# A change to a kernel

A Trainium2 kernel in Tile. Each change is traced through the code before it is run; then its result is given, and at the end why.

## The inputs

From the reference program:

~~~python
D_MODEL = 2048
BATCH = 1
SEQ = 256
DEPTH = 1
ATTN_WIDTH = D_MODEL // 2
RWKV_WIDTH = D_MODEL - ATTN_WIDTH
ATTN_HEAD_DIM = 64
ATTN_HEADS = ATTN_WIDTH // (2 * ATTN_HEAD_DIM)
RWKV_HEAD_SIZE = 64
RWKV_HEADS = RWKV_WIDTH // RWKV_HEAD_SIZE
DECAY_LORA = 64
ICLR_LORA = 64
GATE_LORA = 160
D_FF = 5632
Q_BLOCK = 128
LN_EPS = 1e-5
ATTN_NORM_EPS = 1e-5
GN_EPS = 64e-5
ATTN_COLS = 3 * ATTN_WIDTH
RWKV_COLS = 3 * RWKV_WIDTH + DECAY_LORA + ICLR_LORA + GATE_LORA
IN_COLS = ATTN_COLS + RWKV_COLS
kernel_name = "hymba_diffattn_rwkv7_macaron_deepnorm"
~~~

The reference program's inputs, by name, type and shape:

~~~text
x: float32 [1, 256, 2048]
ffn1_w_gate: float32 [1, 2048, 5632]
ffn1_w_up: float32 [1, 2048, 5632]
ffn1_w_down: float32 [1, 5632, 2048]
ln1_g: float32 [1, 2048]
ln1_b: float32 [1, 2048]
w_in: float32 [1, 2048, 6432]
lambda_q1: float32 [1, 64]
lambda_k1: float32 [1, 64]
lambda_q2: float32 [1, 64]
lambda_k2: float32 [1, 64]
attn_norm_g: float32 [1, 128]
rwkv_mu: float32 [1, 3360]
rwkv_w0: float32 [1, 1024]
rwkv_w2: float32 [1, 64, 1024]
rwkv_a0: float32 [1, 1024]
rwkv_a2: float32 [1, 64, 1024]
rwkv_g2: float32 [1, 160, 1024]
rwkv_k_k: float32 [1, 1024]
rwkv_k_a: float32 [1, 1024]
rwkv_r_k: float32 [1, 16, 64]
rwkv_gn_g: float32 [1, 1024]
rwkv_gn_b: float32 [1, 1024]
w_out: float32 [1, 2048, 2048]
ln2_g: float32 [1, 2048]
ln2_b: float32 [1, 2048]
ffn2_w_gate: float32 [1, 2048, 5632]
ffn2_w_up: float32 [1, 2048, 5632]
ffn2_w_down: float32 [1, 5632, 2048]
ln3_g: float32 [1, 2048]
ln3_b: float32 [1, 2048]
~~~

## The kernel

This version passes the check below. Parts that the changes do not touch are left out, as marked.

~~~python
import math
from contextlib import ExitStack
import numpy as np
import concourse.bass as bass
import concourse.tile as tile
from concourse import mybir
from concourse.masks import make_identity
F32 = mybir.dt.float32
F32R = mybir.dt.float32r
AF = mybir.ActivationFunctionType
ALU = mybir.AluOpType
AX = mybir.AxisListType
P = 128
D = 2048
S = 256
DFF = 5632
NB = 512
AW = 1024
NH = 8
ALPHA = 2.0 ** 0.25
LN_EPS = 1e-5
ATTN_EPS = 1e-5
GN_EPS = 64e-5
LAMBDA_INIT = 0.8 - 0.6 * math.exp(-0.3 * 0)
LDEC = math.exp(-0.5)
SCALE = 64 ** -0.5
LAG = {"ffn": 4, "mix": 2}
NW = {"ffn": 7, "mix": 5}
NRAW = 3
BANKS = {"tr": ("at", 2), "sm": ("sm", 3), "at": ("at", 2)}
BG = 1.6
AT = 0.5
def build(tc, A, out):
    nc = tc.nc
    ctx = ExitStack()
    cp = ctx.enter_context(tc.tile_pool(name="cp", bufs=1))
    sp = ctx.enter_context(tc.tile_pool(name="sp", bufs=2))
    hp = ctx.enter_context(tc.tile_pool(name="hp", bufs=1))
    xp = ctx.enter_context(tc.tile_pool(name="xp", bufs=1))
    wp = ctx.enter_context(tc.tile_pool(name="wp", bufs=1))
    dp = ctx.enter_context(tc.tile_pool(name="dp", bufs=1, space=bass.MemoryType.DRAM))
    pa = ctx.enter_context(tc.tile_pool(name="pa", bufs=3, space=bass.MemoryType.PSUM))
    hp.tile([P, 4 * (S + 2)], F32, tag="H3", name="h3")
    HT = {"lw": "H0", "T1": "H1", "T2": "H2", "k": "H4"}
    uid = [0]
    def nm(s):
        uid[0] += 1
        return f"{s}_{uid[0]}"
    V, SC, G, T = nc.vector, nc.scalar, nc.gpsimd, nc.tensor
    ident = cp.tile([P, P], F32, tag="ident", name="ident")
    make_identity(nc, ident)
    neghalf = cp.tile([P, 1], F32, tag="neghalf", name="neghalf")
    V.memset(neghalf, -0.5)
    xs = [dp.tile([P, D], F32, tag=f"xs{t}", name=f"xs{t}") for t in range(2)]
    xT = {}
    tr_bank = []
    def transpose_split(src, tt, q, store, on_dve=False):
        tr = tr_bank[-1]()
        for j in range(4):
            T.transpose(tr[:, j, :], src[:, j * P:(j + 1) * P], ident)
        split(tr, store, tt, q, on_dve)
    def split(src, store, tt, q, on_dve=False):
        hi = xp.tile([P, 4, P], F32R, tag=f"xh{tt}{q}", name=nm("xh"))
        lo = xp.tile([P, 4, P], F32R, tag=f"xl{tt}{q}", name=nm("xl"))
        (V.tensor_copy if on_dve else SC.copy)(out=hi, in_=src)
        V.tensor_tensor(out=lo, in0=src, in1=hi.bitcast(F32), op=ALU.subtract)
        store[(tt, q)] = (hi, lo)
    def x_lhs(tt, k):
        hi, lo = xT[(tt, k // 4)]
        return hi[:, k % 4, :], lo[:, k % 4, :]
    class Stream:
        def __init__(self):
            self.pend = []
            self.acc = {}
            self.bg = []
            self.credit = {}
            self.hooks = {}
            self.step = 0
            self.slot = 0
        def phase(self, name, pool):
            assert not self.pend
            self.name, self.pool, self.slot = name, pool, 0
        def mm(self, st, tt):
            blk, ki, n, wh, wl = st
            if ki == 0:
                self.acc[tt] = pa.tile([P, NB], F32, tag="acc", name=nm("acc"))
# ... lines 87 to 97 left out
        def block(self, src, c0, w, ks, lhs, done):
            blk = dict(ks=ks, w=w, lhs=lhs, done=done)
            for ki in range(0, len(ks), 2):
                for f in self.hooks.get(self.step, ()):
                    f()
                self.step += 1
                n = 2
                r0 = ks[ki][0]
                raw = wp.tile([P, n, NB], F32, tag="raw", name=nm("raw"), bufs=NRAW)
                pool = wp if self.slot < NW["mix"] else self.pool
                wh, wl = (pool.tile([P, n, NB], F32R, tag=f"{t}{self.slot}", name=nm(t)) for t in ("wh", "wl"))
                self.slot = (self.slot + 1) % NW[self.name]
                g = 1 if self.step == 1 else n
                for k in range(0, n, g):
                    c = slice(k, k + g)
                    nc.sync.dma_start(out=raw[:, c, :w], in_=src[(r0 + k) * P:(r0 + k + g) * P, c0:c0 + w].rearrange("(k p) n -> p k n", p=P))
                for k in range(0, n, g):
                    c = slice(k, k + g)
                    SC.copy(out=wh[:, c, :w], in_=raw[:, c, :w])
                    V.tensor_tensor(out=wl[:, c, :w], in0=raw[:, c, :w], in1=wh[:, c, :w].bitcast(F32), op=ALU.subtract)
                st = (blk, ki, n, wh, wl)
                self.mm(st, 0)
                self.pend.append(st)
                if len(self.pend) > max(0, min(LAG[self.name], self.step // 4 - 1)):
                    self.mm(self.pend.pop(0), 1)
                self.run_bg()
        def flush(self):
            while self.pend:
                self.mm(self.pend.pop(0), 1)
        def spawn(self, gen, rate):
            self.bg.append(gen)
            self.credit[gen] = [0.0, rate]
# ... lines 130 to 142 left out
        def advance(self, g):
            try:
                return next(g) is not None
            except StopIteration:
                self.bg.remove(g)
                return True
        def drain(self, gens):
            while any(g in self.bg for g in gens):
                if not any([self.advance(g) for g in gens if g in self.bg]):
                    assert any([self.advance(g) for g in self.bg if g not in gens])
    stream = Stream()
    KX = [(k, k) for k in range(16)]
    def ln_tail(tt, y, st, gt, bt, last):
        mv = sp.tile([P, 2], F32, tag="mv", name=nm("mv"))
        V.bn_aggr(out=mv, in_=st)
        ve = sp.tile([P, 1], F32, tag="ve", name=nm("ve"))
        V.tensor_scalar(out=ve, in0=mv[:, 1:2], scalar1=LN_EPS, scalar2=None, op0=ALU.add)
        rs = sp.tile([P, 1], F32, tag="rs", name=nm("rs"))
# ... lines 161 to 171 left out
    def load_gb(pool, g, b, tg, tb, after=None):
        gt = (hp if tg == "J1" else pool).tile([P, D], F32, tag=tg, name=nm("lng"))
        bt = pool.tile([P, D], F32, tag=tb, name=nm("lnb"))
        if after is not None:
            G.tensor_copy(out=gt[:, 0:1], in_=after)
            G.tensor_copy(out=bt[:, 0:1], in_=after)
        nc.gpsimd.dma_start(out=gt, in_=g.to_broadcast([P, D]))
        nc.gpsimd.dma_start(out=bt, in_=b.to_broadcast([P, D]))
        return gt, bt
    def ffn(fp, wg, wu, wd, lg, lb, res, last, extra=None):
        y = [fp.tile([P, D], F32, tag=f"y{t}", name=nm("y")) for t in range(2)]
        st = [sp.tile([P, 4, 6], F32, tag=f"st{t}", name=nm("st"), bufs=1) for t in range(2)]
        gb = []
        j0 = 0
        for half, nj in enumerate((6, 5)):
            hT = {}
            sg = {}
            def gate_done(tt, acc):
                s = fp.tile([P, NB], F32, tag="sg", name=nm("sg"), bufs=2)
                SC.activation(out=s, in_=acc, func=AF.Silu)
                sg[tt] = s
            def up_done(tt, acc, j):
                h = fp.tile([P, NB], F32, tag="h", name=nm("h"), bufs=2)
# ... lines 195 to 198 left out
                if j < 3:
                    if tt == 0:
                        hT[j] = hp.tile([P, 4, 4, P], F32R, tag=f"J{j}", name=nm("hh"))
                    hi, lo = hT[j][:, 2 * tt], hT[j][:, 2 * tt + 1]
                else:
                    n = 3 * tt + j - 3
                    o = 8 if n == 3 else 0
                    hl = hp.tile([P, o + 8 * P], F32R, tag=f"H{n}", name=nm("hh"))
# ... lines 207 to 214 left out
            def h_lhs(tt, k, hT=hT):
                hi, lo = hT[(tt, k // 4)]
                return hi[:, k % 4, :], lo[:, k % 4, :]
# ... lines 218 to 221 left out
            def down_done(tt, acc, n, half=half, hT=hT):
                c = slice(n * NB, (n + 1) * NB)
                if half == 0:
                    rc = fp.tile([P, NB], F32, tag="rc", name=nm("rc"), bufs=2)
                    G.tensor_copy(out=rc[:, 0:1], in_=hT[(0, 0)][0][:, 0, 0:1].bitcast(F32))
                    nc.scalar.dma_start(out=rc, in_=res[tt][:, c])
                    V.scalar_tensor_tensor(out=y[tt][:, c], in0=rc, scalar=ALPHA, in1=acc, op0=ALU.mult, op1=ALU.add)
                else:
                    V.tensor_tensor(out=y[tt][:, c], in0=y[tt][:, c], in1=acc, op=ALU.add)
                    V.bn_stats(out=st[tt][:, n, :], in_=y[tt][:, c])
                    if n == 3:
                        ln_tail(tt, [y[tt][:, i * NB:(i + 1) * NB] for i in range(4)], st[tt], gb[0], gb[1], last)
# ... lines 234 to 237 left out
    def mixer_consts(fp, after):
        sc = sp.tile([P, 1], F32, tag="sc", name="sc", bufs=1)
        with tc.issue_after(G.tensor_copy(out=sc, in_=after).ins):
            return mixer_tables(fp)
    def mixer_tables(fp):
        c = {}
        vr = fp.tile([96, P], F32, tag="vr", name="vr")
        V.memset(vr, 0.0)
        def rows(r, ap):
            n = ap.shape[-1] // P
            nc.gpsimd.dma_start(out=vr[r:r + n, :], in_=ap.rearrange("(r c) -> r c", c=P))
# ... lines 249 to 260 left out
        vB = cp.tile([P, 96], F32, tag="vB", name="vB")
        V.tensor_copy(out=vB, in_=vt[:, 0, :96])
        om = cp.tile([P, 83], F32, tag="om", name="om")
        V.tensor_scalar(out=om, in0=vB[:, 0:83], scalar1=-1.0, scalar2=1.0, op0=ALU.mult, op1=ALU.add)
        c["om"] = om
        ge = cp.tile([P, 1], F32, tag="ge", name="ge")
        V.memset(ge, GN_EPS)
        c["ge"] = ge
        ng = cp.tile([P, 1], F32, tag="ng", name="ng")
        V.tensor_scalar(out=ng, in0=vB[:, 83:84], scalar1=1.0 - LAMBDA_INIT, scalar2=None, op0=ALU.mult)
        for k in ("maskq", "bones", "dist", "smask"):
            a = A[k]
            c[k] = cp.tile(list(a.shape), F32, tag=k, name=k)
            nc.gpsimd.dma_start(out=c[k], in_=a)
        lq = fp.tile([P, 4, 64], F32, tag="lq", name="lq")
        for i, k in enumerate(("lambda_q1", "lambda_k1", "lambda_q2", "lambda_k2")):
            nc.gpsimd.dma_start(out=lq[:, i, :], in_=A[k].to_broadcast([P, 64]))
        lp = fp.tile([P, 2, 64], F32, tag="lp", name="lp")
        V.tensor_tensor(out=lp, in0=lq[:, 0:4:2, :], in1=lq[:, 1:4:2, :], op=ALU.mult)
        ls = cp.tile([P, 2], F32, tag="ls", name="ls")
        V.tensor_reduce(out=ls, in_=lp, axis=AX.X, op=ALU.add)
        c["ls"] = ls
        c["vB"], c["ng"] = vB, ng
        return c
    def mix(mp, pq, C):
        vB, om = C["vB"], C["om"]
        def bank(tag, shape=(P, NB)):
            return pq.tile(list(shape), F32, tag=BANKS[tag][0], name=nm(tag), bufs=BANKS[tag][1])
        w_in = A["w_in"][0]
        R0 = 3 * AW
        lora = {}
        ones = {}
        neglam = cp.tile([P, 1], F32, tag="neglam", name="neglam")
        le = cp.tile([P, 2], F32, tag="le", name="le")
        SC.activation(out=le, in_=C["ls"], func=AF.Exp)
        V.tensor_tensor(out=neglam, in0=le[:, 1:2], in1=le[:, 0:1], op=ALU.subtract)
        V.tensor_scalar(out=neglam, in0=neglam, scalar1=-LAMBDA_INIT, scalar2=None, op0=ALU.add)
        def chan_major(acc, tt, widths, dst):
            tot = sum(widths)
            tm = mp.tile([P, NB], F32, tag="tm", name=nm("tm"), bufs=2)
            SC.copy(out=tm[:, :tot], in_=acc[:, :tot])
            tr = bank("tr", (P, 4, P))
            o = 0
            for i, w in enumerate(widths):
                T.transpose(tr[:w, i, :], tm[:, o:o + w], ident)
                o += w
            dst(tr)
        def shift(praw, i, mi, dst, n=P):
            df = mp.tile([P, S], F32, tag="itmp", name=nm("df"))
            SC.activation(out=df[:n], in_=praw[:n, i, 0:S], func=AF.Copy, scale=vB[:n, mi:mi + 1])
            x1 = praw[:n, i, 1:S + 1]
            d = df[:n]
            if len(dst.shape) == 3:
                x1 = x1.rearrange("p (c t) -> p c t", c=4)
                d = d.rearrange("p (c t) -> p c t", c=4)
            V.scalar_tensor_tensor(out=dst, in0=x1, scalar=om[:n, mi:mi + 1], in1=d, op0=ALU.mult, op1=ALU.add)
        def lora_done(tt, acc):
            if tt == 0:
                pr = hp.tile([P, 4, S + 1], F32, tag="J1", name=nm("praw"))
                V.memset(pr[:, :, 0:1], 0.0)
                lora["raw"] = pr
            pr = lora["raw"]
            def dst(tr):
                c = slice(1 + tt * P, 1 + (tt + 1) * P)
                V.tensor_copy(out=pr[:, 0:2, c], in_=tr[:, 0:2, :])
                V.tensor_copy(out=pr[0:32, 2, c], in_=tr[0:32, 2, :])
            chan_major(acc, tt, [P, P, 32], dst)
            if tt == 1:
                tw = mp.tile([P, S], F32, tag="tw", name="tw")
                g1 = mp.tile([P, S], F32, tag="gs1", name="gs1")
                g2 = mp.tile([32, S], F32, tag="gs2", name="gs2")
                shift(pr, 0, 80, tw)
                shift(pr, 1, 81, g1)
                shift(pr, 2, 82, g2, 32)
                SC.activation(out=tw[0:64], in_=tw[0:64], func=AF.Tanh)
                SC.activation(out=g1, in_=g1, func=AF.Sigmoid)
                SC.activation(out=g2, in_=g2, func=AF.Sigmoid)
                lora.update(tw=tw, g1=g1, g2=g2)
        stream.block(w_in, R0 + 3072, 288, KX, x_lhs, lora_done)
        res = {}
        qq = hp.tile([P, 2, 4, S], F32, tag="J2", name="qq")
        Qt = mp.tile([P, 16 * S], F32, tag="Q", name="Q")
        Q = Qt.rearrange("p (a c e t) -> p a c e t", a=4, c=4, e=2)
        class Group:
            def __init__(self, g):
                self.AR = (hp, mp)[g].tile([P, 4, 4, 2, 64], F32, tag=("J0", "ARd")[g], name=nm("AR"))
                self.BK = mp.tile([P, 4, 4, 3, 64], F32, tag=("BKc", "BKd")[g], name=nm("BK"))
                self.vp = mp.tile([P, 4, 64 + S], F32, tag=("vv", "vvd")[g], name=nm("vv"))
                self.vv = self.vp[:, :, 64:]
                V.memset(self.vp[:, :, 0:64], 0.0)
                self.al, self.rh = self.AR[:, :, :, 0, :], self.AR[:, :, :, 1, :]
                self.be, self.ka, self.av = (self.BK[:, :, :, i, :] for i in range(3))
                self.tl = hp.tile([P, 4, S], F32, tag=HT["T2"], name=nm("tl")) if g == 0 else mp.tile([P, 4, S], F32, tag="tl", name=nm("tl"))
                self.cum = hp.tile([P, 4, S], F32, tag=HT["T1"], name=nm("cum")) if g == 0 else qq[:, 1]
        def rwkv_cols(g, prev=None):
            gr = Group(g)
            st = {"prev": prev, "group": gr}
            if prev is not None:
                prev["next"] = st
            st["gen"] = rwkv_group(g, st)
            stream.spawn(st["gen"], BG)
            def done(tt, acc, i):
                if tt == 0:
                    pr = hp.tile([P, 4, S + 1], F32, tag="J1" if g == 0 and i == 2 else "H3", name=nm("praw"))
                    V.memset(pr[:, :, 0:1], 0.0)
                    st["raw"] = pr
                pr = st["raw"]
                chan_major(acc, tt, [P] * 4, lambda tr: SC.copy(out=pr[:, :, 1 + tt * P:1 + (tt + 1) * P], in_=tr))
                if tt == 1:
                    for p in range(4):
                        d = (gr.rh[:, p], gr.ka[:, p], gr.vv[:, p, :])[i]
                        shift(pr, p, 8 * i + 4 * g + p, d)
                    st["rkv"[i]] = True
                    if i == 2:
                        st["gen2"] = rwkv_values(g, st)
                        stream.spawn(st["gen2"], BG)
            for i in (1, 0, 2):
                stream.block(w_in, R0 + i * AW + g * NB, NB, KX, x_lhs, lambda tt, acc, i=i: done(tt, acc, i))
            return st
        def col(i, g, p):
            k = 24 + 8 * i + 4 * g + p
            return vB[:, k:k + 1]
        def v4(t):
            return t.rearrange("p a (c t) -> p a c t", c=4)
        def t4(tag):
            return hp.tile([P, 4, S], F32, tag=HT[tag], name=nm(tag))
        def merge(x):
            return x.rearrange("p a c t -> p (a c) t")
        def rwkv_values(g, st):
            prev = st["prev"]
            while "rk" not in st or (prev is not None and "chain" not in prev):
                yield None
            vp, vv, rk = st["group"].vp, st["group"].vv, st["rk"]
            SV = hp.tile([P, 4, 4, 2, 64], F32, tag="J1", name=nm("SV"))
            st["SV"] = SV
            for p in range(4):
                ps = bank("sm", (P, 4, P))
                for c in range(4):
                    T.transpose(ps[:, c, :], vp[:, p, c * 64:c * 64 + P], ident)
                SC.copy(out=SV[64:128, p, :, 0, :], in_=ps[64:128, :, 0:64])
                SC.copy(out=SV[0:64, p, 0:3, 1, :], in_=ps[0:64, 1:4, 64:128])
                yield 0.3
            ps = bank("sm", (P, 4, P))
            for p in range(4):
                T.transpose(ps[0:64, p, :], vv[:, p, 192:256], ident)
            SC.copy(out=SV[0:64, :, 3, 1, :], in_=ps[0:64, :, 64:128])
            yield 0.3
            for hf in range(2):
                ps = bank("sm", (P, 2, S))
                for p in range(2):
                    T.matmul(ps[:, p, :], C["bones"], rk[:, 2 * hf + p, :], start=True, stop=True)
                V.tensor_tensor(out=vv[:, 2 * hf:2 * hf + 2, :], in0=ps, in1=vv[:, 2 * hf:2 * hf + 2, :], op=ALU.mult)
                yield 0.6
            st["values"] = True
        def rwkv_group(g, st):
            prev, gr = st["prev"], st["group"]
            AR, BK, vv, al, rh, be, ka, av, tl, cum = gr.AR, gr.BK, gr.vv, gr.al, gr.rh, gr.be, gr.ka, gr.av, gr.tl, gr.cum
            wa = cum.rearrange("p a s -> p (a s)")[:, 0:NB]
            nc.scalar.dma_start(out=wa[0:64, :], in_=A["rwkv_w2"][0, :, g * NB:(g + 1) * NB])
            nc.scalar.dma_start(out=wa[64:128, :], in_=A["rwkv_a2"][0, :, g * NB:(g + 1) * NB])
            while "tw" not in lora:
                yield None
            for hf in range(2):
                pw = bank("sm", (P, 2, S))
                pl = bank("sm", (P, 2, S))
                for i in range(2):
                    c0 = (2 * hf + i) * P
                    T.matmul(pw[:, i, :], wa[0:64, c0:c0 + P], lora["tw"][0:64], start=True, stop=True)
                    T.matmul(pl[:, i, :], wa[64:128, c0:c0 + P], lora["tw"][64:128], start=True, stop=True)
                for i in range(2):
                    p = 2 * hf + i
                    SC.activation(out=tl[:, p, :], in_=pw[:, i, :], func=AF.Sigmoid, bias=col(0, g, p))
                    SC.activation(out=av[:, p], in_=pl[:, i, :].rearrange("p (c t) -> p c t", c=4), func=AF.Sigmoid, bias=col(1, g, p))
                yield 0.6
            for p in range(4):
                V.tensor_tensor_scan(out=cum[:, p, :], data0=C["smask"], data1=tl[:, p, :], initial=0.0, op0=ALU.mult, op1=ALU.add)
            yield 1.3
            while "k" not in st:
                yield None
            for p in range(4):
                V.tensor_scalar(out=al[:, p], in0=ka[:, p], scalar1=col(2, g, p), scalar2=-1.0, op0=ALU.mult, op1=ALU.mult)
            SC.activation(out=v4(tl), in_=al, func=AF.Square)
            for p in range(4):
                V.tensor_scalar(out=be[:, p], in0=av[:, p], scalar1=-1.0, scalar2=col(3, g, p), op0=ALU.add, op1=ALU.mult)
            yield 1.0
            for hf in range(2):
                ps = bank("sm", (P, 2, S))
                for p in range(2):
                    T.matmul(ps[:, p, :], C["bones"], tl[:, 2 * hf + p, :], start=True, stop=True)
                V.tensor_scalar(out=tl[:, 2 * hf:2 * hf + 2, :], in0=ps, scalar1=1e-24, scalar2=None, op0=ALU.max)
                yield 0.6
            SC.activation(out=tl, in_=tl, func=AF.Ln)
            SC.activation(out=tl, in_=tl, func=AF.Exp, scale=-0.5)
            V.scalar_tensor_tensor(out=merge(ka), in0=merge(be), scalar=1.0, in1=merge(ka), op0=ALU.add, op1=ALU.mult)
            yield 1.1
            V.tensor_tensor(out=merge(al), in0=merge(al), in1=merge(v4(tl)), op=ALU.mult)
            yield 1.1
            SC.activation(out=tl, in_=cum, func=AF.Exp, scale=LDEC)
            SC.activation(out=cum, in_=cum, func=AF.Exp, scale=-LDEC)
            V.scalar_tensor_tensor(out=merge(av), in0=merge(av), scalar=-1.0, in1=merge(al), op0=ALU.mult, op1=ALU.mult)
            yield 1.1
            V.tensor_tensor(out=merge(ka), in0=merge(ka), in1=merge(v4(tl)), op=ALU.mult)
            yield 1.1
            V.tensor_tensor(out=merge(be[0:64]), in0=merge(av[0:64]), in1=merge(v4(tl)[0:64]), op=ALU.mult)
            V.tensor_tensor(out=merge(av[64:128]), in0=merge(av[64:128]), in1=merge(v4(tl)[64:128]), op=ALU.mult)
            yield 2.2
            PC = mp.tile([P, 4, 4], F32, tag="PC", name=nm("PC"), bufs=2)
# ... lines 468 to 471 left out
                yield None
            V.tensor_tensor(out=merge(rh), in0=merge(rh), in1=merge(v4(cum)), op=ALU.mult)
            yield 1.1
            while prev is not None and "chain" not in prev:
                yield None
            for p in range(4):
                pe = [bank("sm", (P, 4, P)) for e in range(2)]
                for c in range(4):
                    for e in range(2):
                        r = slice(64 * e, 64 * e + 64)
                        T.matmul(pe[e][:, c, :], BK[r, p, c, e:e + 2].rearrange("p a t -> p (a t)"),
                                 AR[r, p, c].rearrange("p a t -> p (a t)"), start=True, stop=True)
                for e in range(2):
                    V.tensor_tensor(out=Q[:, p, :, e, :], in0=pe[e], in1=C["maskq"][:, None, :].to_broadcast([P, 4, P]), op=ALU.mult)
                yield 1.2
            rk = t4("lw")
            for p in range(4):
                V.scalar_tensor_tensor(out=v4(rk)[:, p], in0=rh[:, p], scalar=col(4, g, p), in1=ka[:, p], op0=ALU.mult, op1=ALU.mult)
            st["rk"] = rk
            yield 1.5
            dU = dp.tile([64, 32, 32], F32, tag="dU", name=nm("dU"))
            dY = dp.tile([64, 32, 32], F32, tag="dY", name=nm("dY"))
            dYT = dp.tile([32, 32, 32], F32, tag="dYT", name=nm("dYT"))
            quad = [(d, e, slice(64 * e + 32 * d, 64 * e + 32 * d + 32), slice(32 * d, 32 * d + 32),
                     slice(32 * d + 16 * e, 32 * d + 16 * e + 16)) for d in range(2) for e in range(2)]
            for d, e, rr, cc, uu in quad:
                nc.scalar.dma_start(out=dU[uu].rearrange("u s t -> s u t"),
                                    in_=Q[rr, :, :, e, cc].rearrange("p a c t -> p (a c) t"))
            U = hp.tile([64, 32, 32], F32, tag=HT["T1"], name=nm("U"))
            nc.scalar.dma_start(out=U, in_=dU)
            Y = hp.tile([64, 32, 32], F32, tag=HT["T2"], name=nm("Y"))
# ... lines 503 to 505 left out
            for j in range(31, 0, -1):
                tmp = mp.tile([64, 256], F32, tag="Rs", name=nm("itmp"))
                tv = tmp[:, 0:j * (32 - j)].rearrange("p (a b) -> p a b", a=j)
                V.tensor_tensor(out=tv, in0=U[:, 0:j, j:j + 1].to_broadcast([64, j, 32 - j]),
                                in1=Y[:, j:j + 1, j:32].to_broadcast([64, j, 32 - j]), op=ALU.mult)
                V.tensor_tensor(out=Y[:, 0:j, j:32], in0=Y[:, 0:j, j:32], in1=tv, op=ALU.add)
                if j % 2 == 0:
                    yield 1.5
            V.tensor_copy(out=U, in_=Y.rearrange("p a b -> p b a"))
            nc.scalar.dma_start(out=dY, in_=Y)
            nc.scalar.dma_start(out=dYT, in_=U[0:32])
            while "values" not in st:
                yield None
            SV = st["SV"]
            TT = hp.tile([P, 16, 64], F32, tag=HT["lw"], name=nm("TT"))
# ... lines 521 to 523 left out
            YT = hp.tile([P, 16, 32], F32, tag=HT["T1"], name=nm("YT"))
            PT = hp.tile([P, 16, 32], F32, tag=HT["T2"], name=nm("PT"))
# ... lines 526 to 528 left out
            Qf = Q.rearrange("p a c e t -> p (a c) e t")
            ps = bank("sm", (P, 16, 32))
            for u in range(16):
                for e in range(2):
                    a, b = 64 * e, 64 * e + 32
                    T.matmul(ps[b:b + 32, u, :], Qf[a:a + 32, u, e, 32:64], YT[a:a + 32, u, :], start=True, stop=True)
            V.tensor_copy(out=PT[32:64], in_=ps[32:64])
            SC.copy(out=PT[96:128], in_=ps[96:128])
            yield 0.6
            for e in range(2):
                r = slice(64 * e, 64 * e + 64)
                SC.copy(out=Qf[r, :, e, 0:64], in_=merge(al)[r])
            ps = bank("sm", (P, 16, 32))
            for u in range(16):
                for e in range(2):
                    a, b = 64 * e, 64 * e + 32
                    T.matmul(ps[a:a + 32, u, :], PT[b:b + 32, u, :], TT[b:b + 32, u, 32:64], start=True, stop=True)
            V.tensor_copy(out=TT[0:32, :, 32:64], in_=ps[0:32])
            SC.copy(out=TT[64:96, :, 32:64], in_=ps[64:96])
            yield 0.6
            BT = [hp.tile([P, 8, 2, 64], F32, tag=HT[f"T{i + 1}"], name=nm("BT")) for i in range(2)]
            for h in range(2):
                for e in range(2):
                    r = slice(64 * e, 64 * e + 64)
                    ps = bank("sm", (P, 8, 64))
                    for i in range(8):
                        T.transpose(ps[:, i, :], BK[r, 2 * h + i // 4, i % 4, e:e + 2].rearrange("p a t -> p (a t)"), ident[r, r])
                    SC.copy(out=BT[h][:, :, e, :], in_=ps)
                yield 0.6
            st["cols"] = True
            Yc = be
            St = None
            halves = [slice(0, 64), slice(64, 128)]
            for c in range(4):
                ps = bank("sm", (P, 4, 64))
                for p in range(4):
                    for e in range(2):
                        k = halves[1 - e] if c == 0 else slice(0, P)
                        T.matmul(ps[halves[e], p, :], Q[k, p, c, e, 0:64], SV[k, p, c, e, :], start=True, stop=True)
                Rs = mp.tile([P, 4, 64], F32, tag="Rs", name=nm("Rs"))
                V.tensor_copy(out=Rs, in_=ps)
                yield 2.0
                ps = bank("sm", (P, 4, 64))
                for p in range(4):
                    for e in range(2):
                        r = halves[e]
                        T.matmul(ps[r, p, :], TT[r, 4 * p + c, :], Rs[r, p, :], start=True, stop=True)
                V.tensor_copy(out=SV[0:64, :, c, 0, :], in_=ps[0:64])
                SC.copy(out=SV[64:128, :, c, 1, :], in_=ps[64:128])
                yield 2.0
                if c < 3:
                    ps = bank("sm", (P, 4, 64))
                    for p in range(4):
                        for e in range(2):
                            T.matmul(ps[halves[e], p, :], BT[p // 2][:, 4 * (p % 2) + c, e, :], SV[:, p, c, e, :], start=True, stop=True)
                    Sn = mp.tile([P, 4, 64], F32, tag="St", name=nm("St"), bufs=2)
                    pcb = PC[:, :, c:c + 1].to_broadcast([P, 4, 64])
                    src = ps
                    if c > 0:
                        V.tensor_tensor(out=Sn, in0=ps, in1=St, op=ALU.add)
                        src = Sn
                    for e in range(2):
                        r = halves[e]
                        V.tensor_tensor(out=SV[r, :, c + 1, e, :], in0=src[r], in1=pcb[r], op=ALU.mult)
                    V.tensor_tensor(out=Sn, in0=src, in1=pcb, op=ALU.mult)
                    yield 2.0
                ps = bank("sm", (P, 4, 64))
                first = [True, True]
                for p in range(4):
                    for e in range(2):
                        r = halves[e]
                        T.matmul(ps[r, p, :], SV[:, p, c, e, :], Q[:, p, c, e, 64:128], start=first[e], stop=(c == 0), skip_group_check=True)
                        first[e] = False
                if c > 0:
                    for p in range(4):
                        for e in range(2):
                            r = halves[e]
                            T.matmul(ps[r, p, :], St[r, p, :], AR[r, p, c, 1, :], start=False, stop=True, skip_group_check=True)
                SC.copy(out=Yc[:, :, c, :], in_=ps)
                if c < 3:
                    St = Sn
                yield 2.0
            st["chain"] = True
            gt = (hp, mp)[g].tile([P, 2, NB], F32, tag=("J0", "ARd")[g], name=nm("g2"))
            g2a, g2b = gt[:, 0, :], gt[0:32, 1, :]
            nc.scalar.dma_start(out=g2a, in_=A["rwkv_g2"][0, 0:128, g * NB:(g + 1) * NB])
            nc.scalar.dma_start(out=g2b, in_=A["rwkv_g2"][0, 128:160, g * NB:(g + 1) * NB])
            for hf in range(2):
                h2 = slice(2 * hf, 2 * hf + 2)
                ps = bank("sm", (P, 2, S))
                for p in range(2):
                    T.matmul(ps[:, p, :], C["bones"], Yc[:, 2 * hf + p], start=True, stop=True)
                V.scalar_tensor_tensor(out=merge(Yc[:, h2]), in0=merge(v4(ps)), scalar=-1.0 / 64, in1=merge(Yc[:, h2]), op0=ALU.mult, op1=ALU.add)
                yield 0.6
            sq = ka
            SC.activation(out=merge(sq), in_=merge(Yc), func=AF.Square)
            nrm = sq
            for hf in range(2):
                h2 = slice(2 * hf, 2 * hf + 2)
                ps = bank("sm", (P, 2, S))
                for p in range(2):
                    T.matmul(ps[:, p, :], C["bones"], sq[:, 2 * hf + p], start=True, stop=True)
                SC.activation(out=merge(nrm[:, h2]), in_=merge(v4(ps)), func=AF.Ln, scale=1.0 / 64, bias=C["ge"])
                yield 0.6
            SC.activation(out=merge(nrm), in_=merge(nrm), func=AF.Exp, scale=-0.5)
            yield 0.6
            V.tensor_tensor(out=merge(Yc), in0=merge(Yc), in1=merge(nrm), op=ALU.mult)
            yield 0.6
            for p in range(4):
                V.tensor_scalar(out=Yc[:, p], in0=Yc[:, p], scalar1=col(5, g, p), scalar2=col(6, g, p), op0=ALU.mult, op1=ALU.add)
            yield 0.6
            V.tensor_tensor(out=sq, in0=Yc, in1=v4(vv), op=ALU.add)
            yield 0.6
            st["gate"] = True
            while g == 0 and "v" not in st.get("next", ()):
                yield None
            o = (hp, mp)[g].tile([P, 4, S], F32, tag=("H3", "vvd")[g], name=nm("og"))
            for hf in range(2):
                h2 = slice(2 * hf, 2 * hf + 2)
                ps = bank("sm", (P, 2, S))
                for p in range(2):
                    c0 = (2 * hf + p) * P
                    T.matmul(ps[:, p, :], g2a[:, c0:c0 + P], lora["g1"], start=(p == 0), stop=False, skip_group_check=True)
                for p in range(2):
                    c0 = (2 * hf + p) * P
                    T.matmul(ps[:, p, :], g2b[:, c0:c0 + P], lora["g2"], start=False, stop=True, skip_group_check=True)
                V.tensor_tensor(out=merge(v4(o[:, h2, :])), in0=merge(sq[:, h2]), in1=merge(v4(ps)), op=ALU.mult)
                yield 0.6
            res[2 + g] = o
            st["end"] = True
        def attn_cols(g):
            st = {"q": qq[:, g],
                  "k": hp.tile([P, 4, S], F32, tag=HT["k"], name=nm("k"))}
            vj = hp.tile([P, 2, NB], F32, tag="H5", name=nm("v"))
            vt = [vj[:, t] for t in range(2)]
            st["v"] = vt
            def vdone(tt, acc):
                SC.copy(out=vt[tt], in_=acc)
            def qkdone(tt, acc, n):
                chan_major(acc, tt, [P] * 4, lambda tr: SC.copy(out=st[n][:, :, tt * P:(tt + 1) * P], in_=tr))
                if n == "q" and tt == 1:
                    st["left"] = 2
                    st["gens"] = [attn_heads(g, st, (i, i + 2)) for i in range(2)]
                    for x in st["gens"]:
                        stream.spawn(x, AT)
            stream.block(w_in, 2 * AW + g * NB, NB, KX, x_lhs, vdone)
            stream.block(w_in, AW + g * NB, NB, KX, x_lhs, lambda tt, acc: qkdone(tt, acc, "k"))
            stream.block(w_in, g * NB, NB, KX, x_lhs, lambda tt, acc: qkdone(tt, acc, "q"))
            return st
        def attn_heads(g, st, heads):
            q, k, vt = st["q"], st["k"], st["v"]
            W = 3 * P
            spans = [slice(0, P), slice(P, W)]
            for h in heads:
                slope = 2.0 ** (-8.0 * (4 * g + h + 1) / NH)
                s = mp.tile([P, 2, W], F32, tag="s", name=nm("s"), bufs=2)
                mx = mp.tile([P, 2, 2], F32, tag="mx", name=nm("mx"), bufs=2)
                sm = mp.tile([P, 2, 2], F32, tag="ssum", name=nm("ssum"), bufs=2)
                rr = mp.tile([P, 2, 2], F32, tag="rr", name=nm("rr"), bufs=2)
                pc = [bank("at") for c in range(2)]
                for qb in range(2):
                    for c in range(2):
                        r = slice(64 * c, 64 * c + 64)
                        T.matmul(pc[c][:, spans[qb]], q[r, h, qb * P:(qb + 1) * P], k[r, h, 0:(qb + 1) * P], start=True, stop=True)
                for c in range(2):
                    V.scalar_tensor_tensor(out=s[:, c, :], in0=C["dist"], scalar=-slope / SCALE, in1=pc[c][:, :W], op0=ALU.mult, op1=ALU.add)
# ... lines 695 to 699 left out
                for qb in range(2):
                    for c in range(2):
                        SC.activation(out=s[:, c, spans[qb]], in_=s[:, c, spans[qb]], func=AF.Exp, scale=SCALE,
                                      bias=mx[:, qb, c:c + 1], accum_out=sm[:, qb, c:c + 1])
                V.reciprocal(out=rr, in_=sm)
                V.tensor_scalar(out=rr[:, :, 1], in0=rr[:, :, 1], scalar1=neglam, scalar2=None, op0=ALU.mult)
                for qb in range(2):
# ... lines 707 to 709 left out
                yield 0.6
                tr = bank("at", (P, 4, P))
                for b in range(3):
                    T.transpose(tr[:, b, :], s[:, 0, b * P:(b + 1) * P], ident)
                pT = mp.tile([P, 3, P], F32, tag="pT", name=nm("pT"))
                SC.copy(out=pT, in_=tr[:, 0:3, :])
                yield 0.6
                po = bank("at", (P, 2, P))
                hc = slice(h * P, (h + 1) * P)
                T.matmul(po[:, 0, :], pT[:, 0, :], vt[0][:, hc], start=True, stop=True)
                T.matmul(po[:, 1, :], pT[:, 1, :], vt[0][:, hc], start=True, stop=False)
                T.matmul(po[:, 1, :], pT[:, 2, :], vt[1][:, hc], start=False, stop=True)
                ot = mp.tile([P, 2, P], F32, tag="ot", name=nm("ot"), bufs=2)
                ss = mp.tile([P, 2, 2], F32, tag="ss", name=nm("ss"), bufs=2)
                vr = mp.tile([P, 2, 2], F32, tag="vr", name=nm("vr"), bufs=2)
                fl = mp.tile([P, 2, 2], F32, tag="fl", name=nm("fl"), bufs=2)
                rs = mp.tile([P, 2, 2], F32, tag="ars", name=nm("ars"), bufs=2)
                for qb in range(2):
                    SC.activation(out=ot[:, qb, :], in_=po[:, qb, :], func=AF.Square, scale=2.0 ** -70, accum_out=ss[:, 1, qb:qb + 1])
                V.tensor_scalar(out=ot, in0=po, scalar1=1e18, scalar2=-1e18, op0=ALU.min, op1=ALU.max)
                for qb in range(2):
                    SC.activation(out=ot[:, qb, :], in_=ot[:, qb, :], func=AF.Square, accum_out=ss[:, 0, qb:qb + 1])
                yield 0.6
                V.tensor_scalar(out=vr[:, 0], in0=ss[:, 0], scalar1=1.0 / P, scalar2=ATTN_EPS, op0=ALU.mult, op1=ALU.add)
# ... lines 734 to 742 left out
                yield 0.6
                tr = bank("at", (P, 4, P))
                for qb in range(2):
                    T.transpose(tr[:, qb, :], ot[:, qb, :], ident)
                V.tensor_scalar(out=q[:, h, :], in0=tr[:, 0:2, :].rearrange("p a b -> p (a b)"), scalar1=C["ng"], scalar2=None, op0=ALU.mult)
                yield 0.6
            st["left"] -= 1
            if st["left"] == 0:
                res[g] = q
        def gens(*sts):
            return [g for st in sts for g in [st.get("gen"), st.get("gen2")] + st.get("gens", []) if g is not None]
        r1 = rwkv_cols(0)
        a1 = attn_cols(0)
        r2 = rwkv_cols(1, r1)
        stream.drain(gens(a1))
        a2 = attn_cols(1)
        stream.flush()
        oT = {}
        def ready(q):
            stream.drain(gens((a1, a2, r1, r2)[q]))
            for tt in range(2):
                split(res[q][:, :, tt * P:(tt + 1) * P], oT, tt, q)
        def o_lhs(tt, k):
            hi, lo = oT[(tt, k // 4)]
            return hi[:, k % 4, :], lo[:, k % 4, :]
        st = [sp.tile([P, 4, 6], F32, tag=f"st{t}", name=nm("st"), bufs=1) for t in range(2)]
        gb = []
        parts = [(0, 2), (1,), (3,)]
        rot = [0]
        def mix_bank():
            rot[0] += 1
            return bank(("sm", "at")[rot[0] % 2], (P, 4, P))
        tr_bank.append(mix_bank)
        def o_done(tt, acc, n, i):
            c = slice(n * NB, (n + 1) * NB)
            if i == 0:
                rc = mp.tile([P, NB], F32, tag="tm", name=nm("rc"), bufs=2)
                nc.scalar.dma_start(out=rc, in_=xs[tt][:, c])
                V.scalar_tensor_tensor(out=y[tt][n], in0=rc, scalar=ALPHA, in1=acc, op0=ALU.mult, op1=ALU.add)
            else:
                V.tensor_tensor(out=y[tt][n], in0=y[tt][n], in1=acc, op=ALU.add)
            if i == len(parts) - 1:
                V.bn_stats(out=st[tt][:, n, :], in_=y[tt][n])
                if n == 3:
                    ln_tail(tt, y[tt], st[tt], gb[0], gb[1], False)
        for i, qs in enumerate(parts):
            for q in qs:
                ready(q)
            if i == 0:
                yt = [hp.tile([P, 4, NB], F32, tag="J0", name=nm("y")), mp.tile([P, 4, NB], F32, tag="BKc", name=nm("y"))]
# ... lines 793 to 798 left out
    def ffn_bank(pool):
        return lambda: pool.tile([P, 4, P], F32, tag="tr", name=nm("tr"))
    with tc.tile_pool(name="fp1", bufs=1) as fp, tc.tile_pool(name="pt1", bufs=4, space=bass.MemoryType.PSUM) as pt:
        tr_bank.append(ffn_bank(pt))
        stream.phase("ffn", fp)
        xc = [fp.tile([P, D], F32, tag=f"y{tt}", name=nm("xc")) for tt in range(2)]
        def load_x(tt, q):
            c = slice(q * NB, (q + 1) * NB)
            nc.sync.dma_start(out=xc[tt][:, c], in_=A["x"][0, tt * P:(tt + 1) * P, c])
            transpose_split(xc[tt][:, c], tt, q, xT, tt == 0 and q < 2)
# ... lines 809 to 811 left out
        C = {}
# ... lines 813 to 815 left out
    with tc.tile_pool(name="mp", bufs=1) as mp, tc.tile_pool(name="pq", bufs=1, space=bass.MemoryType.PSUM) as pq:
# ... lines 817 to 819 left out
    with tc.tile_pool(name="fp2", bufs=1) as fp, tc.tile_pool(name="pt2", bufs=4, space=bass.MemoryType.PSUM) as pt:
        tr_bank.append(ffn_bank(pt))
        stream.phase("ffn", fp)
        ffn(fp, A["ffn2_w_gate"][0], A["ffn2_w_up"][0], A["ffn2_w_down"][0], A["ln3_g"], A["ln3_b"], xs, True)
        stream.flush()
    ctx.close()
_INS = ["x", "ffn1_w_gate", "ffn1_w_up", "ffn1_w_down", "ln1_g", "ln1_b", "w_in", "lambda_q1", "lambda_k1",
# ... lines 827 to 829 left out
def constants():
    i = np.arange(P)
    s, t = i[:, None] % 64, i[None, :] % 64
    maskq = np.where(i[None, :] < 64, s < t, s <= t).astype(np.float32)
    bones = (i[:, None] // 64 == i[None, :] // 64).astype(np.float32)
    m = np.concatenate([np.arange(P), np.arange(S) - P])
    dist = (i[:, None] - m[None, :]).astype(np.float32)
    dist = np.where(dist >= 0, dist, np.float32(1e36)).astype(np.float32)
    smask = np.broadcast_to((np.arange(S) % 64 != 0).astype(np.float32), (P, S))
    return {"maskq": maskq, "bones": bones, "dist": dist, "smask": np.ascontiguousarray(smask)}
def kernel(**inputs):
# ... lines 841 to 846 left out
    for n, a in data.items():
        a = np.ascontiguousarray(a)
        arrays[f"in_{n}_dram"] = a
        args[n] = nc.dram_tensor(f"in_{n}_dram", a.shape, mybir.dt.from_np(a.dtype), kind="ExternalInput").ap()
    out = nc.dram_tensor("out_0_dram", (1, S, D), F32, kind="ExternalOutput").ap()
# ... lines 852 to 856 left out
~~~

## The check

Each version is built for the chip and then run in the instruction-level simulator with its race detector on. The run must end, and the outputs must be finite and agree with the reference within bounds. A version can fail by a data race, a semaphore race, a deadlock, NaN or inf, wrong values, a read of memory that it has not written, or a refusal by the build. The simulator fills memory that was never written with NaN and refuses most reads of bytes that still belong to an earlier tile. Tile gives a tile its slot at its first write; tiles of one tag take their slots in the order in which the code first writes them, while other ready work may be reordered; a deadlock over slots is found when the kernel is built.

## Change 1, to the kernel above

~~~diff
--- before.py
+++ after.py
@@ -27,7 +27,7 @@
 LAG = {"ffn": 4, "mix": 2}
 NW = {"ffn": 7, "mix": 5}
 NRAW = 3
-BANKS = {"tr": ("at", 2), "sm": ("sm", 3), "at": ("at", 2)}
+BANKS = {"tr": ("at", 2), "sm": ("sm", 2), "pr": ("pr", 1), "at": ("at", 2)}
 BG = 1.6
 AT = 0.5
 def build(tc, A, out):
@@ -352,13 +352,16 @@
                 self.be, self.ka, self.av = (self.BK[:, :, :, i, :] for i in range(3))
                 self.tl = hp.tile([P, 4, S], F32, tag=HT["T2"], name=nm("tl")) if g == 0 else mp.tile([P, 4, S], F32, tag="tl", name=nm("tl"))
                 self.cum = hp.tile([P, 4, S], F32, tag=HT["T1"], name=nm("cum")) if g == 0 else qq[:, 1]
-        def rwkv_cols(g, prev=None):
+        def rwkv_start(g, prev=None):
             gr = Group(g)
             st = {"prev": prev, "group": gr}
             if prev is not None:
                 prev["next"] = st
             st["gen"] = rwkv_group(g, st)
             stream.spawn(st["gen"], BG)
+            return st
+        def rwkv_cols(g, st):
+            gr = st["group"]
             def done(tt, acc, i):
                 if tt == 0:
                     pr = hp.tile([P, 4, S + 1], F32, tag="J1" if g == 0 and i == 2 else "H3", name=nm("praw"))
@@ -376,7 +379,6 @@
                         stream.spawn(st["gen2"], BG)
             for i in (1, 0, 2):
                 stream.block(w_in, R0 + i * AW + g * NB, NB, KX, x_lhs, lambda tt, acc, i=i: done(tt, acc, i))
-            return st
         def col(i, g, p):
             k = 24 + 8 * i + 4 * g + p
             return vB[:, k:k + 1]
@@ -394,19 +396,19 @@
             SV = hp.tile([P, 4, 4, 2, 64], F32, tag="J1", name=nm("SV"))
             st["SV"] = SV
             for p in range(4):
-                ps = bank("sm", (P, 4, P))
+                ps = bank("pr", (P, 4, P))
                 for c in range(4):
                     T.transpose(ps[:, c, :], vp[:, p, c * 64:c * 64 + P], ident)
                 SC.copy(out=SV[64:128, p, :, 0, :], in_=ps[64:128, :, 0:64])
                 SC.copy(out=SV[0:64, p, 0:3, 1, :], in_=ps[0:64, 1:4, 64:128])
                 yield 0.3
-            ps = bank("sm", (P, 4, P))
+            ps = bank("pr", (P, 4, P))
             for p in range(4):
                 T.transpose(ps[0:64, p, :], vv[:, p, 192:256], ident)
             SC.copy(out=SV[0:64, :, 3, 1, :], in_=ps[0:64, :, 64:128])
             yield 0.3
             for hf in range(2):
-                ps = bank("sm", (P, 2, S))
+                ps = bank("pr", (P, 2, S))
                 for p in range(2):
                     T.matmul(ps[:, p, :], C["bones"], rk[:, 2 * hf + p, :], start=True, stop=True)
                 V.tensor_tensor(out=vv[:, 2 * hf:2 * hf + 2, :], in0=ps, in1=vv[:, 2 * hf:2 * hf + 2, :], op=ALU.mult)
@@ -420,17 +422,13 @@
             nc.scalar.dma_start(out=wa[64:128, :], in_=A["rwkv_a2"][0, :, g * NB:(g + 1) * NB])
             while "tw" not in lora:
                 yield None
-            for hf in range(2):
-                pw = bank("sm", (P, 2, S))
-                pl = bank("sm", (P, 2, S))
-                for i in range(2):
-                    c0 = (2 * hf + i) * P
-                    T.matmul(pw[:, i, :], wa[0:64, c0:c0 + P], lora["tw"][0:64], start=True, stop=True)
-                    T.matmul(pl[:, i, :], wa[64:128, c0:c0 + P], lora["tw"][64:128], start=True, stop=True)
-                for i in range(2):
-                    p = 2 * hf + i
-                    SC.activation(out=tl[:, p, :], in_=pw[:, i, :], func=AF.Sigmoid, bias=col(0, g, p))
-                    SC.activation(out=av[:, p], in_=pl[:, i, :].rearrange("p (c t) -> p c t", c=4), func=AF.Sigmoid, bias=col(1, g, p))
+            for p in range(4):
+                ps = bank("pr", (P, 2, S))
+                c0 = p * P
+                T.matmul(ps[:, 0, :], wa[0:64, c0:c0 + P], lora["tw"][0:64], start=True, stop=True)
+                T.matmul(ps[:, 1, :], wa[64:128, c0:c0 + P], lora["tw"][64:128], start=True, stop=True)
+                SC.activation(out=tl[:, p, :], in_=ps[:, 0, :], func=AF.Sigmoid, bias=col(0, g, p))
+                SC.activation(out=av[:, p], in_=ps[:, 1, :].rearrange("p (c t) -> p c t", c=4), func=AF.Sigmoid, bias=col(1, g, p))
                 yield 0.6
             for p in range(4):
                 V.tensor_tensor_scan(out=cum[:, p, :], data0=C["smask"], data1=tl[:, p, :], initial=0.0, op0=ALU.mult, op1=ALU.add)
@@ -444,7 +442,7 @@
                 V.tensor_scalar(out=be[:, p], in0=av[:, p], scalar1=-1.0, scalar2=col(3, g, p), op0=ALU.add, op1=ALU.mult)
             yield 1.0
             for hf in range(2):
-                ps = bank("sm", (P, 2, S))
+                ps = bank("pr", (P, 2, S))
                 for p in range(2):
                     T.matmul(ps[:, p, :], C["bones"], tl[:, 2 * hf + p, :], start=True, stop=True)
                 V.tensor_scalar(out=tl[:, 2 * hf:2 * hf + 2, :], in0=ps, scalar1=1e-24, scalar2=None, op0=ALU.max)
@@ -475,7 +473,7 @@
             while prev is not None and "chain" not in prev:
                 yield None
             for p in range(4):
-                pe = [bank("sm", (P, 4, P)) for e in range(2)]
+                pe = [bank("sm", (P, 4, P)), bank(("sm", "pr")[p % 2], (P, 4, P))]
                 for c in range(4):
                     for e in range(2):
                         r = slice(64 * e, 64 * e + 64)
@@ -510,7 +508,7 @@
                                 in1=Y[:, j:j + 1, j:32].to_broadcast([64, j, 32 - j]), op=ALU.mult)
                 V.tensor_tensor(out=Y[:, 0:j, j:32], in0=Y[:, 0:j, j:32], in1=tv, op=ALU.add)
                 if j % 2 == 0:
-                    yield 1.5
+                    yield 1.0
             V.tensor_copy(out=U, in_=Y.rearrange("p a b -> p b a"))
             nc.scalar.dma_start(out=dY, in_=Y)
             nc.scalar.dma_start(out=dYT, in_=U[0:32])
@@ -567,7 +565,7 @@
                         T.matmul(ps[halves[e], p, :], Q[k, p, c, e, 0:64], SV[k, p, c, e, :], start=True, stop=True)
                 Rs = mp.tile([P, 4, 64], F32, tag="Rs", name=nm("Rs"))
                 V.tensor_copy(out=Rs, in_=ps)
-                yield 2.0
+                yield 0.6
                 ps = bank("sm", (P, 4, 64))
                 for p in range(4):
                     for e in range(2):
@@ -575,7 +573,7 @@
                         T.matmul(ps[r, p, :], TT[r, 4 * p + c, :], Rs[r, p, :], start=True, stop=True)
                 V.tensor_copy(out=SV[0:64, :, c, 0, :], in_=ps[0:64])
                 SC.copy(out=SV[64:128, :, c, 1, :], in_=ps[64:128])
-                yield 2.0
+                yield 0.6
                 if c < 3:
                     ps = bank("sm", (P, 4, 64))
                     for p in range(4):
@@ -591,7 +589,7 @@
                         r = halves[e]
                         V.tensor_tensor(out=SV[r, :, c + 1, e, :], in0=src[r], in1=pcb[r], op=ALU.mult)
                     V.tensor_tensor(out=Sn, in0=src, in1=pcb, op=ALU.mult)
-                    yield 2.0
+                    yield 0.6
                 ps = bank("sm", (P, 4, 64))
                 first = [True, True]
                 for p in range(4):
@@ -607,7 +605,7 @@
                 SC.copy(out=Yc[:, :, c, :], in_=ps)
                 if c < 3:
                     St = Sn
-                yield 2.0
+                yield 0.6
             st["chain"] = True
             gt = (hp, mp)[g].tile([P, 2, NB], F32, tag=("J0", "ARd")[g], name=nm("g2"))
             g2a, g2b = gt[:, 0, :], gt[0:32, 1, :]
@@ -751,9 +749,11 @@
                 res[g] = q
         def gens(*sts):
             return [g for st in sts for g in [st.get("gen"), st.get("gen2")] + st.get("gens", []) if g is not None]
-        r1 = rwkv_cols(0)
+        r1 = rwkv_start(0)
+        rwkv_cols(0, r1)
+        r2 = rwkv_start(1, r1)
         a1 = attn_cols(0)
-        r2 = rwkv_cols(1, r1)
+        rwkv_cols(1, r2)
         stream.drain(gens(a1))
         a2 = attn_cols(1)
         stream.flush()
~~~

### Trace

1. The hunks in order.
- `BANKS`: tag "sm" drops from 3 slots to 2; a new tag "pr" has 1 slot; "at" keeps 2.
- `rwkv_cols` is split: `rwkv_start` builds `Group(g)`, sets `prev["next"]` and spawns `rwkv_group`; `rwkv_cols(g, st)` streams the r, k, v columns and returns nothing.
- `rwkv_values`: its three `bank` calls move to "pr".
- The low-rank stage: tiles `pw` and `pl` of shape (P, 2, S) become one `ps` of shape (P, 2, S) per `p`, tag "pr".
- The `bones` sum over `tl` moves to "pr".
- `pe[1]` takes "sm" for even `p` and "pr" for odd `p`.
- Five `yield` values shrink (1.5 to 1.0, 2.0 to 0.6).
- Call order: `rwkv_start(1, r1)` now precedes `attn_cols(0)`; `rwkv_cols(1, r2)` follows it.

2. PSUM space. `pa` holds 3 banks. `pq` held sm 3 + at 2; it now holds sm 2 + pr 1 + at 2 = 5. The total stays 8. A (P, 2, S) float32 tile is 2 × 256 × 4 = 2048 bytes, and (P, 4, P) is 4 × 128 × 4 = 2048 bytes: each is exactly one bank.

3. The low-rank stage before the change. `T.matmul(pw[:, i, :], wa[0:64, ...], lora["tw"][0:64], ...)` takes operands from partitions 0 to 63. `T.matmul(pl[:, i, :], wa[64:128, ...], lora["tw"][64:128], ...)` takes them from 64 to 127. The Trainium skill, "TensorE: Matmul & The Clock Gate", states that the row of the tile position follows the operands' start partition, and that matmuls in distinct row groups run at the same time, starting a few nanoseconds apart. So these are two row tiles, at rows 0 and 64. They wrote two live tiles, `pw` and `pl`, hence two banks.

4. The same stage after the change, trip `p = 0`, `c0 = 0`.
- `T.matmul(ps[:, 0, :], wa[0:64, 0:128], lora["tw"][0:64], start=True, stop=True)`: row tile 0, M = 128, output partitions 0 to 127, bytes 0 to 1023 of the "pr" bank.
- `T.matmul(ps[:, 1, :], wa[64:128, 0:128], lora["tw"][64:128], start=True, stop=True)`: row tile 64, partitions 0 to 127, bytes 1024 to 2047 of that same bank.
Both cover all four quadrants. Does anything hold the second until the first has finished? No line stands between them. The two activations come after both. The outputs are disjoint columns, so no data dependency links them, and Tile gives two TensorE instructions queue order only. Queue order makes matmuls start and end in program order; it does not stop two row tiles from overlapping. The Trainium skill, "PSUM — Partial Sum Buffer", states that different row tiles must not access one bank at the same time, that software has to synchronise them, and that two such writes into one bank and quadrant raise the collision error at four or more columns per matmul. Each matmul here writes 256 columns. The suspicion holds: an unordered pair of writes to one PSUM bank.

5. Trips `p = 1, 2, 3` (`c0` = 128, 256, 384) and group `g = 1` repeat the pair. Between trips the single "pr" slot is released only after both `SC.activation` reads, so trip to trip is ordered; the fault lies inside each trip. The written-bits do no harm: the second `start=True` clears bits, not data, and nothing accumulates afterwards. The indices match the old ones, since `c0 = p * P` equals `(2 * hf + i) * P` and the biases `col(0, g, p)`, `col(1, g, p)` are unchanged.

6. `pe` with two "sm" slots. For `p = 0` and `2` both tiles are "sm" and take both slots; for `p = 1` and `3` one is "sm" and one "pr". Row tile `e = 0` writes `pe[0]` and `e = 1` writes `pe[1]`, always two live tiles in two banks. Both are read by `V.tensor_tensor(out=Q[:, p, :, e, :], in0=pe[e], ...)` before `yield 1.2`, so the slots come free.

7. Slot deadlock on "pr" or "sm"? In the printed code each `ps` of these tags is written and read between two yields: in `rwkv_values`, in the `bones` sum, in the chain. A generator that interleaves therefore asks for a slot whose previous readers are already emitted. The "at" tiles, some of which span yields, keep their 2 slots. In `rwkv_values` the transposes read `vp[:, p, ...]` and `vv[:, p, 192:256]` on all 128 partitions, and the `bones` matmuls use the full array, so no second row tile enters the "pr" bank there.

8. The earlier start of group 1. For `g = 1`, `cum` is `qq[:, 1]` and `wa` is its first 512 columns, filled by the two `nc.scalar.dma_start` lines before the matmuls read it. `attn_cols(0)` writes `qq[:, 0]`, a disjoint half. `AR`, `BK`, `vp`, `tl` use tags "ARd", "BKd", "vvd", "tl", with no earlier tile on the printed lines. After the scan the generator stops at `while "k" not in st`, which only `rwkv_cols(1, r2)` releases. `attn_cols(1)` overwrites `qq[:, 1]` later; whether `cum` is dead by then depends on pacing in `run_bg`, which is left out. An earlier start moves the reads of `cum` no later in the printed order of the generator.

9. `prev["next"]` is now set earlier. Its reader is `while g == 0 and "v" not in st.get("next", ())`, and "v" is set only in `done` for `i == 2`, `tt == 1` of group 1. Tag "H3" for `og` still follows the last `praw` of group 1.

10. The smaller `yield` values alter how fast group 0 is emitted against the stream. Between the groups, the order of first writes on shared tags ("J1", "H0" to "H2", "Rs", "St") is held by the flags "chain", "values", "rk". How credits are spent is in `run_bg`, left out, so no finding is drawn from it. A slot cycle from the new pacing is not shown by any printed line.

11. Weighing. Space, indices and slot use close in steps 2, 5, 6 and 7. The pacing questions of steps 8 and 10 are possible only and rest on unprinted lines. The pair in step 4 is present on every schedule and is met at the first trip of group 0, early in the mixer. The forecast is a PSUM bank conflict between the row tiles at 0 and 64 writing `ps[:, 0, :]` and `ps[:, 1, :]`, reported as a data race.

Verdict before the run: it fails with a data race (chance of passing: 6 in 100).

### Result

The version failed with a data race.

~~~text
PsumBankConflict: PSUM bank conflict (core 0): PE WRITE(pr_1052_5681) and the earlier PE WRITE(pr_1052_5681) both use PSUM bank 5, partitions 0-31, and nothing orders them: the earlier instruction is PE instruction #3450 and engine PE is only synchronized with PE instructions through #3431. PSUM collision: two Tensor Engine matmuls from different row tiles (stationary operands at SBUF partitions 0 and 64, tiling mode 64x128) write the same PSUM bank quadrant (partitions 0-127 and 0-127) without ordering. The PE array runs different row tiles of one tiling mode concurrently; on trn2 this is NRT error 1004 (PSUM_COLLISION) at 4 or more fp32 columns per matmul and silently wrong sums at 1-2 columns.
Prior Instruction I-5682 :  PE Matmult wait:S[Activation_49]>=341 out=[dt.float32@pr_1052_5681_set:[[512, 128], [1, 256]]] in=[dt.float32@tw_5666_set:[[256, 64], [1, 256]], dt.float32@cum_1039_5618_set:[[1024, 64], [1, 128]]] start_tensor_calc=True stop_tensor_calc=True tile_size=(64, 128) tile_position=(0, 0)  update:S[PE_49]++1
Current Instruction I-5683 :  PE Matmult wait:S[DMAHW5_49]>=576 out=[dt.float32@pr_1052_5681_set+256:[[512, 128], [1, 256]]] in=[dt.float32@tw_5666_set+16384:[[256, 64], [1, 256]], dt.float32@cum_1039_5618_set+65536:[[1024, 64], [1, 128]]] start_tensor_calc=True stop_tensor_calc=True tile_size=(64, 128) tile_position=(64, 0)  update:S[PE_49]++1
~~~

## Trying a fix

Step 4 found it: I-5682 at tile_position (0, 0) writes ps[:, 0, :] and I-5683 at (64, 0) writes ps[:, 1, :], both in pr_1052_5681, bank 5. Each bank's tenancy must hold one row tile, with its reads before the next; that still needs only "pr".

~~~diff
--- before.py
+++ after.py
@@ -423,12 +423,15 @@
             while "tw" not in lora:
                 yield None
-            for p in range(4):
-                ps = bank("pr", (P, 2, S))
-                c0 = p * P
-                T.matmul(ps[:, 0, :], wa[0:64, c0:c0 + P], lora["tw"][0:64], start=True, stop=True)
-                T.matmul(ps[:, 1, :], wa[64:128, c0:c0 + P], lora["tw"][64:128], start=True, stop=True)
-                SC.activation(out=tl[:, p, :], in_=ps[:, 0, :], func=AF.Sigmoid, bias=col(0, g, p))
-                SC.activation(out=av[:, p], in_=ps[:, 1, :].rearrange("p (c t) -> p c t", c=4), func=AF.Sigmoid, bias=col(1, g, p))
-                yield 0.6
+            for hf in range(2):
+                for b, dst in enumerate((v4(tl), av)):
+                    r = slice(64 * b, 64 * b + 64)
+                    ps = bank("pr", (P, 2, S))
+                    for i in range(2):
+                        c0 = (2 * hf + i) * P
+                        T.matmul(ps[:, i, :], wa[r, c0:c0 + P], lora["tw"][r], start=True, stop=True)
+                    for i in range(2):
+                        p = 2 * hf + i
+                        SC.activation(out=dst[:, p], in_=v4(ps)[:, i], func=AF.Sigmoid, bias=col(b, g, p))
+                    yield 0.6
             for p in range(4):
                 V.tensor_tensor_scan(out=cum[:, p, :], data0=C["smask"], data1=tl[:, p, :], initial=0.0, op0=ALU.mult, op1=ALU.add)
~~~

Both matmuls into each ps now come from one row tile. The next ps waits for the slot release, hence for both activations and the matmuls they read. There are still eight matmuls, eight activations, four yields of 0.6 and five mixer banks; every p of tl and av is written once before the scan. The risk left is a fault hidden behind this one: the earlier start of group 1 and the smaller yields depend on run_bg, which is left out. Chance of passing: 82 in 100.

The patched version passed the check.

The run confirms that the patched version passes, and with it that no fault in the earlier start of group 1 or the smaller yields shows in the simulator; it was not run on a chip. The patch cures the fault and keeps every other hunk, though no run tested any of these alone. It gives up the overlap of the two row tiles in this stage. The try says that each tenancy must hold one row tile; that is stricter than the rule, since a wait between the two row tiles, or outputs in different quadrants, would also do. The `pe` pair already has two live tiles, so it needs no mending.

## Why change 1 failed

The deciding rule stands in the message and in the Trainium skill, "PSUM — Partial Sum Buffer": different row tiles of one tiling mode run concurrently and must not write one bank and quadrant unless software orders them. The earlier kernel was protected because it issued the two products into `pw` and `pl`, two live tiles in two banks.

A chip would be harmed too (not run): 256 columns is past the four at which that page reports error 1004.

The trace in hindsight. Step 4 decided it, and the first run bore it out. Steps 8 and 10 left the pacing open because `run_bg` is left out. The failing version's build went through, so no slot cycle formed there, and the patched version was built as well. The patched version keeps the new yields, `rwkv_start(1, r1)` and the `pe` tags, so the simulator found no fault in them together; on a chip they are not run.

To carry over. When a change merges two PSUM tiles into one bank, check the start partition of each matmul's operands: matmuls from different row tiles of one tiling mode that write the same quadrants need separate live tiles, or a wait or an explicit drain between them, even when their output columns are disjoint.
